# Hybrid block: gated linear attention, linear recurrence, gated merge, routed experts

A Trainium2 kernel in Tile, and a series of changes to it. Each change is traced through the code, then its result is given.

The kernel normalizes 528 tokens (16 meta rows and 512 inputs) in five row tiles, transposes them on the tensor engine and keeps them as a high and a low F32R part in `hnH` and `hnL`. Weights come through the queue `W`: SP loads raw pieces into two `raw_slots`, `prep` splits each cut of a piece into a high and a low part in one of three `hl_slots`, and `dense` multiplies the three products into PSUM. The attention heads, the recurrence and the merge take those weights strictly in the order of `W.seq`, and the expert layer prefetches its own weights into slots that earlier phases give back. All PSUM tiles share eight slots of tag `ps`, and generated semaphore waits order readers and writers of each tile. The start phase and the last output projection are additionally pinned to code order by `manual_schedule`.

## The inputs

The reference program's inputs, by name, type and shape:

~~~text
x: float32 [1, 512, 1024]
meta_tokens: float32 [16, 1024]
norm1_g: float32 [1, 1024]
w_in: float32 [1, 1024, 6144]
hg_lower_bounds: float32 [2, 512]
hg_norm_g: float32 [1, 512]
conv_w: float32 [1, 4, 1024]
conv_b: float32 [1, 1024]
lru_w_r: float32 [1, 8, 128, 128]
lru_b_r: float32 [1, 1024]
lru_w_i: float32 [1, 8, 128, 128]
lru_b_i: float32 [1, 1024]
lru_lambda: float32 [1, 1024]
w_up_a: float32 [1, 512, 1024]
w_up_b: float32 [1, 1024, 1024]
w_out: float32 [1, 1024, 1024]
norm2_g: float32 [1, 1024]
w_group: float32 [1, 1024, 4]
b_group: float32 [1, 4]
w_router: float32 [1, 4, 1024, 8]
b_router: float32 [1, 4, 8]
w_gate: float32 [1, 32, 1024, 512]
w_up: float32 [1, 32, 1024, 512]
w_down: float32 [1, 32, 512, 1024]
final_g: float32 [1024]
~~~

## The kernel

This version passes the check below. Parts that the changes do not touch are left out, as marked.

~~~python
import math
from contextlib import ExitStack
import concourse.bass as bass
import concourse.tile as tile
from concourse import mybir
from concourse._compat import with_exitstack
F32 = mybir.dt.float32
F32R = mybir.dt.float32r
BF16 = mybir.dt.bfloat16
I32 = mybir.dt.int32
U8 = mybir.dt.uint8
U32 = mybir.dt.uint32
AF = mybir.ActivationFunctionType
OP = mybir.AluOpType
AX = mybir.AxisListType
T = 512
M = 16
N = T + M
D = 1024
KD = D // 128
H = 4
NB = 8
NE = 32
FE = 512
CAP = 64
EPS = 1e-6
BIG = 3.0e38
PARTS = ((0, 256), (256, 528))
PARTS4 = ((0, 256), (252, 528))
NLATE = 9
EV1, EV2 = 2, 5
LEVELS = (64, 32, 16, 8, 4, 2, 1)
@with_exitstack
def hybrid_block_kernel(ctx: ExitStack, tc: tile.TileContext, x, meta, norm1_g, w_in, hg_lb,
# ... lines 35 to 38 left out
    PE, ACT, DVE, POOL, SP = nc.tensor, nc.scalar, nc.vector, nc.gpsimd, nc.sync
    x2, out2 = x[0], out[0]
    w_in2, wua, wub, wout2 = w_in[0], w_up_a[0], w_up_b[0], w_out[0]
    const = ctx.enter_context(tc.tile_pool(name="const", bufs=1))
    psum = ctx.enter_context(tc.tile_pool(name="psum", bufs=8, space=bass.MemoryType.PSUM))
    big = ctx.enter_context(tc.tile_pool(name="big", bufs=1))
    misc = ctx.enter_context(tc.tile_pool(name="misc", bufs=1, side="right"))
    dram = ctx.enter_context(tc.tile_pool(name="dram", bufs=1, space=bass.MemoryType.DRAM))
# ... lines 47 to 49 left out
    def add_slots(pool, names):
        for n in names:
            pool_of[n] = pool
            free.append(n)
    def uniq(name):
        seq[0] += 1
        return f"{name}_{seq[0]}"
    def slot(shape, dtype, name):
        s = free.pop(0)
        return pool_of[s].tile(shape, dtype, name=uniq(name), tag=s), s
    def give(*ss):
        free.extend(ss)
    def ms(tag, shape, dtype, name):
        return misc.tile(shape, dtype, name=uniq(name), tag="m" + tag)
    def ps(shape, name, dtype=F32):
        return psum.tile(shape, dtype, name=name, tag="ps")
    def bc_row(ap1d, n):
        return bass.AP(tensor=ap1d.tensor, offset=ap1d.offset, ap=[[0, 128], [1, n]])
    def split(hi, lo, src, he, le):
        if he is ACT:
            ACT.activation(hi, src, AF.Copy)
        else:
            he.tensor_copy(hi, src)
        le.tensor_sub(lo, src, hi.bitcast(F32))
    ident = const.tile([128, 128], F32, name="ident")
    tri = const.tile([128, 128], BF16, name="tri")
    mhalf = const.tile([128, 4], F32, name="mhalf")
    DVE.memset(mhalf, -0.5)
    epsc = const.tile([128, 1], F32, name="epsc")
    DVE.memset(epsc, EPS)
    warm = const.tile([128, 1], F32, name="warm")
    ACT.activation(warm, epsc, AF.Square)
    def rms_scale(dst, ss, n):
        ACT.activation(dst, ss, AF.Identity, scale=1.0 / n, bias=epsc[:dst.shape[0]])
        POOL.tensor_tensor(dst, dst, mhalf[:dst.shape[0], :dst.shape[1]], op=OP.pow)
    add_slots(big, [f"s{i}" for i in range(13)])
    raw_slots = [free.pop(0) for _ in range(2)]
    hl_slots = [free.pop(0) for _ in range(3)]
    cnt = {"raw": 0, "hl": 0}
    def raw_tile(shape, src):
        s = raw_slots[cnt["raw"] % 2]
        cnt["raw"] += 1
        t_ = big.tile(shape, F32, name=uniq("raw"), tag=s)
        srcs = src if isinstance(src, list) else [src]
        n = shape[1] // len(srcs)
        for i, a in enumerate(srcs):
            SP.dma_start(t_[:, n * i:n * i + n], a)
        return t_
    def hl_tile(shape, src, he, le):
        s = hl_slots[cnt["hl"] % 3]
        cnt["hl"] += 1
        t_ = big.tile([shape[0], 2] + list(shape[1:]), F32R, name=f"hl{cnt['hl']}", tag=s)
        split(t_[:, 0], t_[:, 1], src, he, le)
        return t_[:, 0], t_[:, 1]
    class Weights:
        def __init__(self):
            self.seq, self.raw, self.ready = [], [], []
            self.ri = 0
        def columns(self, src, c0, he, le):
            K = src.shape[0]
            self.seq.append((src[:, c0:c0 + 256].rearrange("(k p) c -> p k c", p=128),
                             [128, K // 128, 256], [slice(0, 128), slice(128, 256)], he, le))
        def rows(self, src, r0, he, le):
            n = src.shape[1]
            self.seq.append((src[r0:r0 + 256].rearrange("(k p) c -> p k c", p=128),
                             [128, 2, n], [slice(0, n // 2), slice(n // 2, n)], he, le))
        def blocks(self, srcs, b0, he, le):
            self.seq.append(([src[b0:b0 + 2].rearrange("b i j -> i b j") for src in srcs],
                             [128, 2 * len(srcs), 128], [slice(0, 128)], he, le))
        def load(self):
            if self.ri < len(self.seq):
                src, shape, cuts, he, le = self.seq[self.ri]
                self.ri += 1
                t_ = raw_tile(shape, src)
                self.raw += [(t_[:, :, c], he[i] if isinstance(he, tuple) else he, le) for i, c in enumerate(cuts)]
        def prep(self):
            if not self.raw:
                self.load()
            if self.raw:
                src, he, le = self.raw.pop(0)
                self.ready.append(hl_tile(list(src.shape), src, he, le))
            if len(self.raw) < 2:
                self.load()
        def next(self):
            while len(self.ready) < 1:
                self.prep()
            return self.ready.pop(0)
    W = Weights()
    for h in (0, 2):
        for base in (512, 1024, 0, 1536):
            W.columns(w_in2, base + 128 * h, (POOL, ACT) if (h, base) == (0, 512) else ACT, POOL)
    for b in range(0, NB, 2):
        W.columns(w_in2, 2048 + 128 * b, ACT, POOL)
        W.columns(w_in2, 3072 + 128 * b, ACT, POOL)
        W.blocks([w_r[0], w_i[0]], b, ACT, POOL)
    for j in range(0, KD, 2):
        he = DVE if j else ACT
        W.columns(w_in2, 4096 + 128 * j, he, POOL)
        if 0 < j < KD - 2:
            W.rows(wout2, 128 * (j - 2), DVE, POOL)
        W.columns(wua, 128 * j, he, POOL)
        W.columns(w_in2, 5120 + 128 * j, he, POOL)
        W.columns(wub, 128 * j, he, POOL)
    for j in (KD - 4, KD - 2):
        W.rows(wout2, 128 * j, DVE, POOL)
    def dense(outs, cols_, nk, aH, aL, w_=None):
        wh, wl = w_ or W.next()
        for k in range(nk):
            if k == nk // 2 and len(W.ready) < 2:
                W.prep()
            for w, a in ((wh, aH), (wh, aL), (wl, aH)):
                for o, (c0, c1) in zip(outs, cols_):
                    PE.matmul(o[:, :c1 - c0], w[:, k, :], hsl(a, k, c0, c1),
                              start=(k == 0 and w is wh and a is aH),
                              stop=(k == nk - 1 and w is wl))
            yield
    def proj(all_tokens, use, parts=PARTS, w=None):
        if all_tokens:
            pp = [ps([128, b - a], "pj") for a, b in parts]
            yield from dense(pp, parts, KD, hnH, hnL)
            use(pp)
        else:
            p_ = ps([128, 512], "pj")
            yield from dense([p_], [(M, N)], KD, hnH, hnL, w)
            use(p_)
    def interleave(main, sides, every):
        sides = list(sides)
        n = 0
        for _ in main:
            n += 1
            if sides and n % every == 0:
                g_ = sides.pop(0)
                if next(g_, "end") != "end":
                    sides.append(g_)
        return sides
    def open_tmp(name):
        g_ = tc.tile_pool(name=name, bufs=1, side="right", reuse_waits="tile")
        return g_, g_.__enter__()
    tp, tmp = open_tmp("start")
    jp = tmp.tile([128, 128], I32, name="jp")
    POOL.iota(jp, pattern=[[1, 128]], base=0, channel_multiplier=-1)
    DVE.tensor_scalar(ident, jp, 0.0, None, op0=OP.is_equal)
    DVE.tensor_scalar(tri, jp, 0.0, None, op0=OP.is_gt)
    hnH, hnL, hn_s = [], [], []
    for i in range(2):
        a, s = slot([128, 4, N], F32R, "hnH")
        b, s2 = slot([128, 4, N], F32R, "hnL")
        hnH.append(a)
        hnL.append(b)
        hn_s += [s, s2]
    def hsl(lst, k, a, b):
        return lst[k // 4][:, k % 4, a:b]
    g1row = tmp.tile([1, D], F32, name="g1row")
    ACT.dma_start(g1row, norm1_g)
    ones1 = tmp.tile([1, 128], F32, name="ones1")
    DVE.memset(ones1, 1.0)
    rows = tmp.tile([84, 128], F32, name="rows")
    xt = [tmp.tile([128, D], F32, name="xt", bufs=5) for _ in range(5)]
    for i in (0, 1, 4, 2, 3):
        t_ = xt[i]
        if i == 0:
            SP.dma_start(t_[:M], meta)
            SP.dma_start(t_[M:], x2[:128 - M])
        else:
            SP.dma_start(t_[:min(128, N - 128 * i)], x2[128 * i - M:min(128 * i - M + 128, N - M)])
        if i == 4:
            W.load()
    g1p = [ps([128, 512], "g1p") for _ in range(2)]
    for q in range(2):
        PE.matmul(g1p[q], ones1, g1row[:, 512 * q:512 * q + 512], start=True, stop=True)
    R = {}
    r0 = 0
    for nm, src, n in (("hgg", hg_norm_g[0], 4), ("lb0", hg_lb[0], 4), ("lb1", hg_lb[1], 4),
                       ("cw", conv_w[0].rearrange("a b -> (a b)"), 32), ("cb", conv_b[0], 8),
                       ("br", b_r[0], 8), ("bi", b_i[0], 8), ("lam", lam[0], 8)):
        SP.dma_start(rows[r0:r0 + n], src.rearrange("(a b) -> a b", b=128))
        R[nm] = (r0, r0 + n)
        r0 += n
    rs1, hn1 = {}, {}
    def stats1(i):
        n = min(128, N - 128 * i)
        ss = tmp.tile([128, 1], F32, name="ss1", bufs=5)
        sq = tmp.tile([128, D], F32, name="sq", bufs=1)
        ACT.activation(sq[:n], xt[i][:n], AF.Square, accum_out=ss[:n])
        rs = tmp.tile([128, 1], F32, name="rs1", bufs=5)
        rms_scale(rs[:n], ss[:n], D)
        rs1[i] = rs
    def norm1(i):
        n = min(128, N - 128 * i)
        hn = tmp.tile([128, D], F32, name="hn", bufs=3)
        for q in range(2):
            DVE.scalar_tensor_tensor(hn[:n, 512 * q:512 * q + 512], xt[i][:n, 512 * q:512 * q + 512], rs1[i][:n],
                                     g1p[q][:n], op0=OP.mult, op1=OP.mult)
        hn1[i] = hn
    def columns1(i):
        n = min(128, N - 128 * i)
        c0 = 128 * i
        for q in range(2):
            p = ps([128, 4, 128], "pT")
            for k in range(4):
                PE.transpose(p[:, k, :n], hn1[i][:n, (4 * q + k) * 128:(4 * q + k + 1) * 128], ident[:n, :n])
            ACT.activation(hnH[q][:, :, c0:c0 + n], p[:, :, :n], AF.Copy)
            DVE.tensor_sub(hnL[q][:, :, c0:c0 + n], p[:, :, :n], hnH[q].bitcast(F32)[:, :, c0:c0 + n])
    pp, w2 = {}, []
    def first(j, i, passes=(0, 1, 2)):
        c0, c1 = PARTS[i]
        if (j, i) not in pp:
            pp[j, i] = ps([128, 272], "pj")
        for n in passes:
            w, a = ((0, hnH), (0, hnL), (1, hnH))[n]
            for k in range(KD):
                PE.matmul(pp[j, i][:, :c1 - c0], w2[j][w][:, k], hsl(a, k, c0, c1), start=(k == 0 and n == 0),
                          stop=(k == KD - 1 and n == 2))
    order = tc.manual_schedule(engines={PE.engine, DVE.engine, ACT.engine, POOL.engine})
    order.__enter__()
    stats1(0)
    stats1(1)
    stats1(4)
    norm1(0)
    norm1(1)
    w2.append(W.next())
    columns1(0)
    columns1(1)
    first(0, 0)
    stats1(2)
    norm1(2)
    stats1(3)
    w2.append(W.next())
    columns1(2)
    norm1(3)
    first(1, 0, (0, 1))
    norm1(4)
    columns1(3)
    columns1(4)
    W.prep()
    first(1, 0, (2,))
    first(0, 1)
    first(1, 1)
    order.__exit__(None, None, None)
    pp = [[pp[j, i] for i in range(2)] for j in range(2)]
    cols = const.tile([128, r0], F32, name="cols")
    p = ps([128, 512], "pc")
    PE.transpose(p[:, :r0], rows[:r0], ident[:r0, :r0])
    DVE.tensor_copy(cols, p[:, :r0])
    def col(nm, i=None):
        a, b = R[nm]
        return cols[:, a:b] if i is None else cols[:, a + i:a + i + 1]
    lbt = const.tile([128, 5, 4], F32, name="lbt")
    LB = lbt[:, 0]
# ... lines 299 to 305 left out
    FA, FB, NFA = lbt[:, 1], lbt[:, 2], lbt[:, 3]
# ... lines 307 to 309 left out
    hb = const.tile([128, 16], F32, name="hb")
    DVE.tensor_scalar(hb, cols[:, R["br"][0]:R["bi"][1]], 0.5, None, op0=OP.mult)
    spt = const.tile([128, 6, 8], F32, name="spt")
    C4, NC4, y_, s_, s2_, a_ = (spt[:, i] for i in range(6))
    DVE.tensor_scalar(a_, col("lam"), -1.0, 0.0, op0=OP.mult, op1=OP.max)
    DVE.scalar_tensor_tensor(y_, col("lam"), -1.0, col("lam"), op0=OP.mult, op1=OP.min)
    ACT.activation(y_, y_, AF.Exp)
    DVE.tensor_scalar(s_, y_, 2.0, None, op0=OP.add)
# ... lines 318 to 328 left out
    nln2 = const.tile([128, 2], F32, name="nln2")
# ... lines 330 to 334 left out
    def tw(name, shape=(128, N), dtype=F32):
        return tmp.tile(list(shape), dtype, name=uniq(name), tag="tw", bufs=7)
    rmask = tmp.tile([128, N], F32, name="rmask")
# ... lines 338 to 342 left out
    lmask = tmp.tile([128, 7, 4, 64], U8, name="lmask")
    for li, m in enumerate(LEVELS):
# ... lines 345 to 348 left out
        POOL.affine_select(out=m1, in_=m1, pattern=[[2 * m, nb], [0, m]],
                           compare_op=OP.is_ge, fill=0.0, base=m - 1, channel_multiplier=-1)
        DVE.tensor_copy(lmask[:, li], m1[:, None, :].to_broadcast([128, 4, 64]))
    oaH, s = slot([128, 4, T], F32R, "oaH")
# ... lines 353 to 355 left out
    def use_f(h):
        def f(pp):
            sg = tw("sg")
            kk = tmp.tile([128, N], F32, name="kk", bufs=4)
            for (a, b), p_ in zip(PARTS, pp):
                ACT.activation(sg[:, a:b], p_[:, :b - a], AF.Tanh, scale=0.5)
            DVE.tensor_scalar(kk, sg, NFA[:, h:h + 1], FA[:, h:h + 1], op0=OP.mult, op1=OP.add)
            ACT.activation(sg, sg, AF.Ln, scale=FA[:, h:h + 1], bias=FB[:, h:h + 1])
            G[h] = tmp.tile([128, N], F32, name="g", bufs=4)
            DVE.tensor_tensor_scan(G[h], rmask, sg, 0.0, op0=OP.mult, op1=OP.add)
            Kk[h] = kk
        return f
    def use_q(h):
        def f(p_):
            QT[h] = tmp.tile([128, T], F32, name="qT", bufs=4)
            ACT.activation(QT[h], p_, AF.Copy)
        return f
    def use_v(h):
        def f(pp):
            VT[h] = tmp.tile([128, N], F32, name="vT", bufs=2)
            for (a, b), p_ in zip(PARTS, pp):
                DVE.tensor_copy(VT[h][:, a:b], p_[:, :b - a])
        return f
    def use_og(h):
        def f(p_):
            SO[h] = tmp.tile([128, T], F32, name="so", bufs=2)
            ACT.activation(SO[h], p_, AF.Tanh, scale=0.5)
            POOL.tensor_scalar(SO[h], SO[h], 1.0, 0.5, op0=OP.add, op1=OP.mult)
        return f
    def head_proj(h, kinds):
        for mk, al in kinds:
            for hh in (h, h + 1):
                yield from proj(al, mk(hh))
    FVQ = ((use_f, True), (use_v, True), (use_q, False))
    OG = ((use_og, False),)
    def hgrn_head(h):
        g = G[h]
        kk, qT, vT = Kk[h], QT[h], VT[h]
        gr = g[:, M:]
        E, Z = {}, {}
        def halves(ap, m):
            v_ = ap.rearrange("p (b u i) -> p b u i", u=2, i=m)
            return v_[:, :, 0, :], v_[:, :, 1, :]
        def decay(li):
# ... lines 400 to 404 left out
            if m > 1:
# ... lines 406 to 409 left out
                ACT.activation(e, e, AF.Exp)
            else:
                gL, gU = halves(gr, m)
                DVE.tensor_sub(eU, gU, gL)
                ACT.activation(eU, eU, AF.Exp)
        def weigh(li):
            if li >= len(LEVELS):
                return
            m = LEVELS[li]
            z = Z[li] = tw("z", [128, T])
            zL, zU = halves(z, m)
            eL, eU = halves(E.pop(li), m)
            if m > 1:
                DVE.tensor_mul(zL, halves(kk[:, M:], m)[0], eL)
            else:
                DVE.tensor_copy(zL, halves(kk[:, M:], m)[0])
            DVE.tensor_mul(zU, halves(qT, m)[1], eU)
# ... lines 427 to 433 left out
        v = tmp.tile([128, 5, 128], F32, name="v", bufs=2)
# ... lines 435 to 440 left out
        sc = tmp.tile([128, 4, 128], F32, name="sc", bufs=2)
# ... lines 442 to 448 left out
        qg = tmp.tile([128, T], F32, name="qg", bufs=2)
        ACT.activation(qg, gr, AF.Exp)
        ge = tmp.tile([128, 4], F32, name="gend", bufs=2)
# ... lines 452 to 457 left out
        kt = tmp.tile([128, 4, 128], F32, name="kt", bufs=2)
# ... lines 459 to 465 left out
        S = []
        pl = None
        for li, m in enumerate(LEVELS):
# ... lines 469 to 474 left out
            if li < 4:
# ... lines 476 to 478 left out
                st = tmp.tile([128, 128], F32, name="st", bufs=8)
                if li == 0:
                    DVE.tensor_copy(st, pS)
                else:
                    DVE.scalar_tensor_tensor(st, S[-1], ge[:, li - 1:li], pS,
                                             op0=OP.mult, op1=OP.add)
                S.append(st)
            weigh(li + 2)
            decay(li + 3)
# ... lines 488 to 492 left out
        for c in range(4):
            PE.matmul(po[:, c], qg[:, 128 * c:128 * (c + 1)], S[c], start=True, stop=False)
            PE.matmul(po[:, c], sc[:, c], v[:, c + 1], start=False, stop=True)
        ss = tmp.tile([128, 4], F32, name="ss2", bufs=2)
        sq = tmp.tile([128, 128], F32, name="sq2", bufs=2)
        for c in range(4):
            ACT.activation(sq, po[:, c], AF.Square, accum_out=ss[:, c:c + 1])
        rs = tmp.tile([128, 4], F32, name="rs2", bufs=2)
        rms_scale(rs, ss, 128)
        on = tw("on", [128, 4, 128])
        DVE.tensor_tensor(on, po, rs[:, :, None].to_broadcast([128, 4, 128]), op=OP.mult)
        yield
        yield
        pt = ps([128, 4, 128], "pt")
        for c in range(4):
            PE.transpose(pt[:, c], on[:, c], ident)
        o32 = tw("o32", [128, T])
        DVE.scalar_tensor_tensor(o32, pt.rearrange("p c t -> p (c t)"), col("hgg", h), SO[h],
                                 op0=OP.mult, op1=OP.mult)
        split(oaH[:, h], oaL[:, h], o32, ACT, POOL)
        yield
    def chain(*gs):
        for g_ in gs:
            yield from g_
    run = lambda g_: [None for _ in g_]
    for j in range(2):
        use_f(j)(pp[j])
    run(head_proj(0, FVQ[1:]))
    rest = interleave(chain(head_proj(0, OG), head_proj(2, FVQ)), [hgrn_head(0), hgrn_head(1)], EV1)
    for g_ in rest:
        run(g_)
    obH, obL, ob_s = [], [], []
    def add_ob():
        for lst, nm in ((obH, "obH"), (obL, "obL")):
            t_, s = slot([128, 4, T], F32R, nm)
            lst.append(t_)
            ob_s.append(s)
    add_ob()
    sides = [hgrn_head(2), hgrn_head(3)]
    def end_heads():
        for g_ in sides:
            run(g_)
        sides.clear()
        tp.__exit__(None, None, None)
        late = ctx.enter_context(tc.tile_pool(name="late", bufs=1, side="right", reuse_waits="tile"))
        add_slots(late, [f"t{i}" for i in range(NLATE)])
    def lru():
        L2 = ms("F", [128, 2, N], F32, "l2")
        iv = L2[:, 0]
        tail = None
        gp = tc.tile_pool(name="gelu", bufs=1, reuse_waits="tile")
        pool_of["g"] = gp.__enter__()
        for b0 in range(0, NB, 2):
            bs = (b0, b0 + 1)
            XC = ms("AH"[b0 // 2 % 2], [128, 2, N], F32, "xc")
            RR = ms("C", [128, 2, N], F32, "r")
            TH = ms("D", [128, 2, N], F32, "th")
            GE = (ms("E", [128, 2, T], F32, "ge") if b0 % 4 else
                  pool_of["g"].tile([128, 2, T], F32, name=uniq("ge"), tag="g"))
            XH = {}
            WG = []
            def use_lx(b):
                def f(pp):
                    xc = XC[:, b - b0]
                    for (a, c), p_ in zip(PARTS, pp):
                        ACT.activation(xc[:, a:c], p_[:, p_.shape[1] - (c - a):], AF.Identity,
                                       scale=col("cw", 24 + b), bias=col("cb", b))
# ... lines 560 to 568 left out
            def gates(b):
                xh, i = XH[b], b - b0
                r, th = RR[:, i], TH[:, i]
                for gi, dst in enumerate((r, iv)):
                    pg = [ps([128, 272], "pg") for _ in PARTS]
                    for w, a in ((0, 0), (0, 1), (1, 0)):
                        for (c0, c1), p_ in zip(PARTS, pg):
                            PE.matmul(p_[:, :c1 - c0], WG[w][:, 2 * gi + i], xh[:, a, c0:c1], start=(w == 0 and a == 0), stop=(w == 1))
                    for (c0, c1), p_ in zip(PARTS, pg):
                        ACT.activation(dst[:, c0:c1], p_[:, :c1 - c0], AF.Tanh, scale=0.5, bias=hb[:, 8 * gi + b:8 * gi + b + 1])
                ACT.activation(th, r, AF.Tanh, scale=C4[:, b:b + 1], bias=C4[:, b:b + 1])
                DVE.scalar_tensor_tensor(XC[:, i], iv, 1.0, XC[:, i], op0=OP.add, op1=OP.mult)
            def use_ly(b):
                def f(p_):
                    c, ge = math.sqrt(2 / math.pi), GE[:, b - b0]
                    ACT.activation(ge, p_, AF.Square, scale=math.sqrt(0.044715 * c))
                    DVE.scalar_tensor_tensor(ge, ge, c, p_, op0=OP.add, op1=OP.mult)
                    ACT.activation(ge, ge, AF.Tanh)
                    DVE.scalar_tensor_tensor(ge, ge, 1.0, p_, op0=OP.add, op1=OP.mult)
                return f
# ... lines 589 to 622 left out
        late2 = ctx.enter_context(tc.tile_pool(name="late2", bufs=1, reuse_waits="tile"))
# ... lines 624 to 636 left out
    def tk(lst, t, a=0, b=D):
        return lst[t // 2][:, t % 2, a:b]
    mg_s = [free.pop(0) for _ in range(2)]
    EW = [(w[0].rearrange("e (p k) c -> p e k c", p=128), nk) for w, nk in ((w_gate, 8), (w_up, 8), (w_down, 4))]
    last_p = NE // 2 - 1
    CUTS = [[(e, e + 1, k, k + 4, 0, 512) for k in (0, 4) for e in (0, 1)]] * 2 + \
# ... lines 643 to 654 left out
    nxt = [0]
    def note(tab, t_, s, cut):
        e0, e1, k0, k1, c0, c1 = cut
        for e in range(e0, e1):
            for k in range(k0, k1):
                for c in range(c0, c1, 512):
                    tab[e, k, c] = (t_[:, e - e0, k - k0, c - c0:c - c0 + 512], s)
    def fetch(t_, s, piece):
        m, p, e0, e1, k0, k1, c0, c1 = piece
        SP.dma_start(t_, EW[m][0][:, 2 * p + e0:2 * p + e1, k0:k1, c0:c1])
        note(at.setdefault((m, p), {}), t_, s, piece[2:])
    def prefetch(n=len(pieces)):
        while n and nxt[0] < len(pieces) and free:
            n -= 1
            piece = pieces[nxt[0]]
            nxt[0] += 1
            e0, e1, k0, k1, c0, c1 = piece[2:]
            t_, s = slot([128, e1 - e0, k1 - k0, c1 - c0], F32, "wx")
            fetch(t_, s, piece)
    def weight(tab, e, k, c0):
        return tab[e, k, c0][0]
    def take(m, p):
        tab = at.pop((m, p))
        return tab, sorted({s for _, s in tab.values() if s})
    def gate(dst):
        got = []
        run(proj(False, got.append))
        ACT.activation(dst, got[0], AF.Sigmoid)
    def up(nk, aH, aL):
        p_ = ps([128, 512], "pj")
        run(dense([p_], [(0, T)], nk, aH, aL))
        return p_
    def out_proj(mg):
        for half in range(2):
            wh, wl = W.next()
            W.prep()
            for t in range(4):
                p_ = ps([128, 512], "po2")
                for k in range(2):
                    for a, w in ((0, wh), (0, wl), (1, wh)):
                        PE.matmul(p_, mg[:, a, k, 128 * t:128 * t + 128], w[:, k, :],
                                  start=(k == 0 and a == 0 and w is wh), stop=(k == 1 and a == 1))
                hs = tk(h32, t, 512 * half, 512 * half + 512)
                DVE.tensor_add(hs, hs, p_)
    def merge():
        prev = None
        for jj in range(KD // 2):
            gA = ms("AB"[jj % 2], [128, 2, T], F32, "gA")
            gB = ms("CD"[jj % 2], [128, 2, T], F32, "gB")
            mg = big_or_late(mg_s[jj == KD // 2 - 1], [128, 2, 2, T], F32R, "mg")
            prefetch(1)
            for i in range(2):
                gate(gA[:, i])
            if 0 < jj < KD // 2 - 1:
                out_proj(prev)
            for i in range(2):
                DVE.tensor_mul(gA[:, i], gA[:, i], up(4, [oaH], [oaL]))
            if jj == KD // 2 - 1:
                give(*oa_s)
            for i in range(2):
                gate(gB[:, i])
            if jj == KD // 2 - 1:
                give(*hn_s)
                prefetch()
            else:
                prefetch(1)
            for i in range(2):
                DVE.tensor_mul(gB[:, i], gB[:, i], up(KD, obH, obL))
                DVE.tensor_add(gA[:, i], gA[:, i], gB[:, i])
                split(mg[:, 0, i], mg[:, 1, i], gA[:, i], ACT, POOL)
            prev, before = mg, prev
        return before, prev
    def big_or_late(s, shape, dtype, name):
        return pool_of[s].tile(shape, dtype, name=uniq(name), tag=s)
    mg2, mg = merge()
    g2k = const.tile([128, 8], F32, name="g2k")
    SP.dma_start(g2k, norm2_g[0].rearrange("(p k) -> p k", k=8))
    gf8 = const.tile([8, 128], F32, name="gf8")
    SP.dma_start(gf8, final_g.rearrange("(k p) -> k p", p=128))
    rw = ms("H", [128, 800], F32, "rw")
    wrt = rw[:, :256].rearrange("p (g k e) -> p g k e", g=4, k=8)
    wgr = rw[:, 256:288].rearrange("p (k g) -> p k g", k=8)
    wr = rw[:, 288:].rearrange("p (k e) -> p k e", k=8)
    SP.dma_start(wrt, w_router[0].rearrange("g (p k) e -> p g k e", k=8))
    SP.dma_start(wgr, w_group[0].rearrange("(p k) g -> p k g", k=8))
    brow = const.tile([128, 40], F32, name="brow")
    DVE.memset(brow[:, 4:8], -BIG)
    SP.dma_start(brow[:, :4], bc_row(b_group[0], 4))
    SP.dma_start(brow[:, 8:], bc_row(b_router[0].rearrange("g e -> (g e)"), 32))
    DVE.memset(wr[:, :, 4:8], 0.0)
    DVE.memset(wr[:, :, 40:], 0.0)
    DVE.tensor_mul(wr[:, :, :4], wgr, g2k[:, :, None].to_broadcast([128, 8, 4]))
    for g_ in range(4):
        DVE.tensor_mul(wr[:, :, 8 + 8 * g_:16 + 8 * g_], wrt[:, g_], g2k[:, :, None].to_broadcast([128, 8, 8]))
    iota1 = const.tile([128, CAP], F32, name="iota1")
    POOL.iota(iota1, pattern=[[1, CAP]], base=1, channel_multiplier=0, allow_small_or_imprecise_dtypes=True)
    iotau = const.tile([128, NE], U32, name="iotau")
    POOL.iota(iotau, pattern=[[1, NE]], base=0, channel_multiplier=0)
    onesb = const.tile([128, 128], BF16, name="onesb")
    DVE.memset(onesb, 1.0)
    rt = ms("D", [128, 1020], F32, "rt")
    nrt = [0]
    def rtile(shape):
        n = math.prod(shape)
        nrt[0] += n
        names = "abcd"[:len(shape)]
        return rt[:, nrt[0] - n:nrt[0]].rearrange(f"p ({' '.join(names)}) -> p {' '.join(names)}",
                                                  **dict(zip(names, shape)))
    LG = rtile([4, 40])
    SEL = const.tile([128, 4, NE], BF16, name="SEL")
    TAB = const.tile([128, 4, NE // 2, 12], BF16, name="TAB")
    RS = const.tile([128, 2, 4], F32, name="RS")
    def tt(n, nm, dtype=F32):
        return const.tile([128] + (n if isinstance(n, list) else [n]), dtype, name=nm, bufs=1)
    HD = dram.tile([T, D], F32, name="HD")
    def norm2(t):
        ACT.dma_start(HD[128 * t:128 * t + 128], tk(h32, t))
        sq = ms("E", [128, D], F32, "sqh")
        ACT.activation(sq, tk(h32, t), AF.Square, accum_out=RS[:, 0, t:t + 1])
        rms_scale(RS[:, 1, t:t + 1], RS[:, 0, t:t + 1], D)
    def transposed(t):
        hT = ms("ACFG"[t], [128, 8, 128], F32, "hT")
        hv = tk(h32, t).rearrange("p (j k) -> p k j", k=8)
        for q in range(2):
            p_ = ps([128, 4, 128], "pT")
            for k in range(4):
                PE.transpose(p_[:, k], hv[:, 4 * q + k, :], ident)
            ACT.activation(hT[:, 4 * q:4 * q + 4], p_, AF.Copy)
        return hT
    TV = [[rtile([4, 8]), rtile([4, 8]).bitcast(U32)] for _ in range(2)]
    og, ml, O12 = rtile([4, 4]), rtile([4, 4, 8]), rtile([4, 2, NE])
    def top(vals, t, lvl):
        v, i_ = (a[:, t] for a in TV[lvl])
        DVE.max(v, vals)
        DVE.max_index(i_, v, vals)
        return i_
    lgT, two = rtile([2, 128]), rtile([40])
    DVE.tensor_add(two, ident[:, :40], ident[:, 64:104])
    def logits(t, hT):
        pl = ps([128, 512], "plg")
        for k in range(8):
            u = 64 * (k % 2)
            PE.matmul(pl[u:u + 64, :128], wr[:, k], hT[:, k], start=(k < 2), stop=(k >= 6))
        DVE.tensor_copy(lgT[:, t % 2], pl[:, :128])
        return pl
    def choose(t, pl):
        PE.matmul(pl[:, 128:168], lgT[:, t % 2], two, start=True, stop=True)
        DVE.scalar_tensor_tensor(LG[:, t], pl[:, 128:168], RS[:, 1, t:t + 1], brow, op0=OP.mult, op1=OP.add)
        gi = top(LG[:, t, 0:8], t, 0)
        DVE.tensor_tensor(og[:, t], iotau[:, :4], gi[:, 0:1].to_broadcast([128, 4]), op=OP.not_equal)
        DVE.scalar_tensor_tensor(ml[:, t], og[:, t][:, :, None].to_broadcast([128, 4, 8]), -BIG,
                                 LG[:, t, 8:].rearrange("p (g e) -> p g e", g=4), op0=OP.mult, op1=OP.add)
        ei = top(ml[:, t].rearrange("p g e -> p (g e)"), t, 1)
        DVE.tensor_tensor(O12[:, t], iotau[:, None, :].to_broadcast([128, 2, NE]),
                          ei[:, 0:2][:, :, None].to_broadcast([128, 2, NE]), op=OP.is_equal)
        DVE.tensor_add(SEL[:, t], O12[:, t, 0], O12[:, t, 1])
    def ranks(t, pr):
        for i in range(t + 1):
            PE.matmul(pr[:, t], tri if i == t else onesb, SEL[:, i], start=(i == 0), stop=(i == t))
        DVE.scalar_tensor_tensor(RK[:, t], pr[:, t], 1.0, SEL[:, t], op0=OP.add, op1=OP.mult)
    def weights():
# ... lines 816 to 834 left out
        TV_ = TAB.rearrange("p t a (c i) -> p (t a) c i", i=3)
# ... lines 836 to 839 left out
    def onehots(oh, rk, ts=range(4)):
        for t in ts:
            DVE.tensor_tensor(oh[:, t].rearrange("p (e s) -> p e s", e=2),
                              iota1[:, None, :].to_broadcast([128, 2, CAP]),
                              rk[:, t][:, :, None].to_broadcast([128, 2, CAP]),
                              op=OP.is_equal)
    def by_slot(p, rows):
# ... lines 847 to 849 left out
        sw = const.tile([128, 4], F32, name="sw", bufs=3)
        DVE.tensor_reduce(sw, pw[:, :12].rearrange("p (c i) -> p c i", i=3), axis=AX.X, op=OP.add)
        DVE.tensor_scalar(sw[:, 3:4], sw[:, 3:4], 2.0 * T, None, op0=OP.add)
        if rows:
            idx = const.tile([128, 1], I32, name="idx", bufs=1)
# ... lines 855 to 859 left out
    def token_onehots(i, sw):
        oht = OHT[:, i]
        DVE.tensor_scalar(oht, iotat, sw[:, 3:4], None, op0=OP.is_equal)
        return oht
    def operand():
        xv = XG.rearrange("s (p k) -> s k p", k=8)
        for q in range(2):
            p_ = ps([128, 4, 128], "pxs")
            for k in range(4):
                PE.transpose(p_[:, k], xv[:, 4 * q + k], ident)
            gains(q, p_)
    def gains(q, p_):
        DVE.tensor_tensor(XS[:, 4 * q:4 * q + 4], p_,
                          g2k[:, 4 * q:4 * q + 4][:, :, None].to_broadcast([128, 4, 128]), op=OP.mult)
    def up_proj(w2, name):
        p_ = ps([128, FE], name)
        for k in range(8):
            for e in range(2):
                PE.matmul(p_[CAP * e:CAP * e + CAP], XS[:, k, CAP * e:CAP * e + CAP],
                          weight(w2, e, k, 0), start=(k == 0), stop=(k == 7))
        return p_
    def glu(pg, pu, sw):
        ACT.activation(HG, pg, AF.Silu, scale=sw[:, 2:3])
        DVE.scalar_tensor_tensor(HG, pu, sw[:, 2:3], HG, op0=OP.mult, op1=OP.mult)
    def hidden_T():
        pt = ps([128, 4, 128], "pht")
        hv = HG.rearrange("s (p k) -> s k p", k=4)
        for k in range(4):
            PE.transpose(pt[:, k], hv[:, k], ident)
        ACT.activation(HT, pt.rearrange("p f s -> p (f s)"), AF.Copy)
    def down_steps(p_, w2, half, ks):
        for k in ks:
            for e in range(2):
                PE.matmul(p_[CAP * e:CAP * e + CAP], HT[:, 128 * k + CAP * e:128 * k + CAP * e + CAP],
                          weight(w2, e, k, 512 * half), start=(k == 0), stop=(k == 3))
    def down_proj(w2, half, sw):
        p_ = ps([128, 512], "py")
        down_steps(p_, w2, half, range(4))
        yh = Y[half][:, 0]
        ACT.activation(yh, p_, AF.Copy, scale=sw[:, 0:1])
        DVE.scalar_tensor_tensor(Y[half][:, 1], p_, sw[:, 0:1], yh.bitcast(F32), op0=OP.mult, op1=OP.subtract)
    def combine(oht, half):
        for t in range(4):
            p_ = ps([128, 512], "pcb")
            for i in range(2):
                PE.matmul(p_, oht[:, 128 * t:128 * t + 128], Y[half][:, i],
                          start=(i == 0), stop=(i == 1))
            hs = tk(h32, t, 512 * half, 512 * half + 512)
            DVE.tensor_add(hs, hs, p_)
    def ahead(p):
        onehots(OH, RK[:, :, 2 * p:2 * p + 2])
        return by_slot(p, True)
    give(*ob_s)
    prefetch()
    out_proj(mg2)
    give(mg_s[0], *raw_slots)
    prefetch()
    wo = [W.next() for _ in range(2)]
    order = tc.manual_schedule(engines={PE.engine, DVE.engine})
    order.__enter__()
    hts, pls = [], []
    OHI = ms("B", [128, 1024], F32, "OHI")
    OH = OHI[:, :256].bitcast(BF16).rearrange("p (t s) -> p t s", t=4)
    iotat = OHI[:, 256:768]
    RK = OHI[:, 768:896].rearrange("p (t e) -> p t e", t=4)
    POOL.iota(iotat, pattern=[[1, T]], base=0, channel_multiplier=0, allow_small_or_imprecise_dtypes=True)
    def last(t, half):
        p_ = ps([128, 512], "po2")
        wh, wl = wo[half]
        for k in range(2):
            for a, w in ((0, wh), (0, wl), (1, wh)):
                PE.matmul(p_, mg[:, a, k, 128 * t:128 * t + 128], w[:, k, :],
                          start=(k == 0 and a == 0 and w is wh), stop=(k == 1 and a == 1))
        hs = tk(h32, t, 512 * half, 512 * half + 512)
        DVE.tensor_add(hs, hs, p_)
    def early(t):
        norm2(t)
        hts.append(transposed(t))
    def slots0(t):
        ranks(t, pr)
        onehots(OH0, RK[:, :, 0:2], [t])
    def dispatch(t, half):
        PE.matmul(px[half], OH0[:, t], tk(h32, t, 512 * half, 512 * half + 512), start=(t == 0), stop=(t == 3))
    for t in range(2):
        for half in range(2):
            last(t, half)
    early(0)
    last(2, 0)
    pls.append(logits(0, hts[0]))
    last(2, 1)
    choose(0, pls[0])
    early(1)
    last(3, 0)
    pls.append(logits(1, hts[1]))
    pr = ps([128, 4, NE], "prk")
    OH0 = ms("C", [128, 4, 128], F32, "OH0")
    slots0(0)
    early(2)
    last(3, 1)
    give(mg_s[1], *hl_slots)
    prefetch()
    choose(1, pls[1])
# ... lines 962 to 978 left out
    XG = ms("A", [128, D], F32, "XG")
    ACT.activation(XG[:, :512], px[0], AF.Copy)
    DVE.tensor_copy(XG[:, 512:], px[1])
    XS = ms("C", [128, 8, 128], F32, "XS")
# ... lines 983 to 988 left out
    def feed(m, p, f):
        tab, ss = take(m, p)
        r = f(tab)
        if (m, p) == (2, last_p - 2):
            gfb_s.append(ss.pop())
        give(*ss)
        prefetch()
        return r
    for p in range(last_p + 1):
# ... lines 998 to 1000 left out
        if p == 0:
            OHT = ms("D", [128, 2, 512], F32R, "OHT")
            Y = [ms(c, [128, 2, 512], F32R, "Y") for c in "EF"]
            HG_ = ms("G", [128, 2, 512], F32, "HG")
            HG, HT = HG_[:, 0], HG_[:, 1]
# ... lines 1006 to 1032 left out
        if p == 0:
            rm = const.tile([128, 1], F32, name="rm")
# ... lines 1035 to 1037 left out
            rr = const.tile([1, 8], F32, name="rr")
# ... lines 1039 to 1041 left out
            rounds = const.tile([1, 1], I32, name="rounds")
# ... lines 1043 to 1047 left out
    SS = tt([3, 4], "ssf")
# ... lines 1049 to 1078 left out
    with tc.If(nr > 0):
        XG = ms("A", [128, D], F32, "XG")
# ... lines 1081 to 1122 left out
_INS = ['x', 'meta_tokens', 'norm1_g', 'w_in', 'hg_lower_bounds', 'hg_norm_g', 'conv_w', 'conv_b',
        'lru_w_r', 'lru_b_r', 'lru_w_i', 'lru_b_i', 'lru_lambda', 'w_up_a', 'w_up_b', 'w_out',
        'norm2_g', 'w_group', 'b_group', 'w_router', 'b_router', 'w_gate', 'w_up', 'w_down', 'final_g']
_OUTS = [((1, 512, 1024), 'float32')]
def kernel(**inputs):
# ... lines 1128 to 1134 left out
    for name in _INS:
        a = _np.ascontiguousarray(inputs[name])
        arrays[f"in_{name}_dram"] = a
        args.append(nc.dram_tensor(f"in_{name}_dram", a.shape, _mybir.dt.from_np(a.dtype), kind="ExternalInput").ap())
    for i, (shape, dtype) in enumerate(_OUTS):
        dt = _mybir.dt.from_np(_np.dtype(dtype))
        args.append(nc.dram_tensor(f"out_{i}_dram", shape, dt, kind="ExternalOutput").ap())
# ... lines 1142 to 1147 left out
~~~

## The check

Each version is built for the chip and then run in the instruction-level simulator with its race detector on. The run must end, and the outputs must be finite and agree with the reference within bounds. A version can fail by a data race (a PSUM bank conflict among them), a semaphore race, a deadlock, NaN or inf, wrong values, a read of memory that it has not written, or a refusal by the build. The simulator fills memory that was never written with NaN and refuses most reads of bytes that still belong to an earlier tile. Tile gives a tile its slot at its first write; tiles of one tag take their slots in the order in which the code first writes them, while other ready work may be reordered; a deadlock over slots is found when the kernel is built.

## Change 1, to the kernel above

~~~diff
--- before.py
+++ after.py
@@ -121,7 +121,7 @@
                 src, shape, cuts, he, le = self.seq[self.ri]
                 self.ri += 1
                 t_ = raw_tile(shape, src)
-                self.raw += [(t_[:, :, c], he[i] if isinstance(he, tuple) else he, le) for i, c in enumerate(cuts)]
+                self.raw += [(t_[:, :, c], he, le) for c in cuts]
         def prep(self):
             if not self.raw:
                 self.load()
@@ -137,7 +137,7 @@
     W = Weights()
     for h in (0, 2):
         for base in (512, 1024, 0, 1536):
-            W.columns(w_in2, base + 128 * h, (POOL, ACT) if (h, base) == (0, 512) else ACT, POOL)
+            W.columns(w_in2, base + 128 * h, ACT, POOL)
     for b in range(0, NB, 2):
         W.columns(w_in2, 2048 + 128 * b, ACT, POOL)
         W.columns(w_in2, 3072 + 128 * b, ACT, POOL)
@@ -204,15 +204,16 @@
     ones1 = tmp.tile([1, 128], F32, name="ones1")
     DVE.memset(ones1, 1.0)
     rows = tmp.tile([84, 128], F32, name="rows")
-    xt = [tmp.tile([128, D], F32, name="xt", bufs=5) for _ in range(5)]
-    for i in (0, 1, 4, 2, 3):
-        t_ = xt[i]
+    xt = []
+    for i in range(5):
+        t_ = tmp.tile([128, D], F32, name="xt", bufs=5)
+        xt.append(t_)
         if i == 0:
             SP.dma_start(t_[:M], meta)
             SP.dma_start(t_[M:], x2[:128 - M])
         else:
             SP.dma_start(t_[:min(128, N - 128 * i)], x2[128 * i - M:min(128 * i - M + 128, N - M)])
-        if i == 4:
+        if i == 1:
             W.load()
     g1p = [ps([128, 512], "g1p") for _ in range(2)]
     for q in range(2):
@@ -225,7 +226,7 @@
         SP.dma_start(rows[r0:r0 + n], src.rearrange("(a b) -> a b", b=128))
         R[nm] = (r0, r0 + n)
         r0 += n
-    rs1, hn1 = {}, {}
+    rs1, hn1 = [], []
     def stats1(i):
         n = min(128, N - 128 * i)
         ss = tmp.tile([128, 1], F32, name="ss1", bufs=5)
@@ -233,14 +234,14 @@
         ACT.activation(sq[:n], xt[i][:n], AF.Square, accum_out=ss[:n])
         rs = tmp.tile([128, 1], F32, name="rs1", bufs=5)
         rms_scale(rs[:n], ss[:n], D)
-        rs1[i] = rs
+        rs1.append(rs)
     def norm1(i):
         n = min(128, N - 128 * i)
         hn = tmp.tile([128, D], F32, name="hn", bufs=3)
         for q in range(2):
             DVE.scalar_tensor_tensor(hn[:n, 512 * q:512 * q + 512], xt[i][:n, 512 * q:512 * q + 512], rs1[i][:n],
                                      g1p[q][:n], op0=OP.mult, op1=OP.mult)
-        hn1[i] = hn
+        hn1.append(hn)
     def columns1(i):
         n = min(128, N - 128 * i)
         c0 = 128 * i
@@ -264,7 +265,6 @@
     order.__enter__()
     stats1(0)
     stats1(1)
-    stats1(4)
     norm1(0)
     norm1(1)
     w2.append(W.next())
@@ -274,9 +274,10 @@
     stats1(2)
     norm1(2)
     stats1(3)
+    columns1(2)
     w2.append(W.next())
-    columns1(2)
     norm1(3)
+    stats1(4)
     first(1, 0, (0, 1))
     norm1(4)
     columns1(3)
~~~

The first weight split loses its POOL share, `xt` loads run in index order with `W.load()` after tile 1, `rs1` and `hn1` become appended lists, and the start steps are reordered. Two things are to be checked: whether position `i` in `rs1` and `hn1` holds tile `i`'s data at each use, and whether the three `hn` buffers rotate without a cycle under `manual_schedule`.

`rs1.append(rs)` runs once per `stats1` call, and those calls now stand in the order 0, 1, 2, 3, 4, with `stats1(4)` behind `norm1(3)`. `hn1.append(hn)` runs once per `norm1` call, also 0 to 4. Index `i` in either list is therefore tile `i`, and each entry exists before its use: `norm1(4)` follows `stats1(4)`, and `columns1(2)` follows `norm1(2)`. Tile 4 has 528 - 512 = 16 rows, and only `norm1(4)` reads its scale, for those 16. The tuple branch goes together with `(POOL, ACT)`, its only user, so `he` is always one engine.

`hn` has three buffers. `norm1(3)` takes the buffer of tile 0 and `norm1(4)` that of tile 1; the readers, the transposes in `columns1(0)` and `columns1(1)`, stand before `first(0, 0)` on the pinned PE queue and need neither later tile. The loads of the five `xt` tiles have five buffers and wait for no engine, and `W.load()` after tile 1 supplies both cuts that the two `W.next()` calls split. Every wait points back to an earlier line.

Verdict: it passes the check.

Result: the version passed the check.

## Change 2, on top of change 1

~~~diff
--- before.py
+++ after.py
@@ -136,20 +136,19 @@
             return self.ready.pop(0)
     W = Weights()
     for h in (0, 2):
-        for base in (512, 1024, 0, 1536):
+        for base in (512, 0, 1024, 1536):
             W.columns(w_in2, base + 128 * h, ACT, POOL)
     for b in range(0, NB, 2):
         W.columns(w_in2, 2048 + 128 * b, ACT, POOL)
         W.columns(w_in2, 3072 + 128 * b, ACT, POOL)
         W.blocks([w_r[0], w_i[0]], b, ACT, POOL)
     for j in range(0, KD, 2):
-        he = DVE if j else ACT
-        W.columns(w_in2, 4096 + 128 * j, he, POOL)
+        W.columns(w_in2, 4096 + 128 * j, DVE, POOL)
         if 0 < j < KD - 2:
             W.rows(wout2, 128 * (j - 2), DVE, POOL)
-        W.columns(wua, 128 * j, he, POOL)
-        W.columns(w_in2, 5120 + 128 * j, he, POOL)
-        W.columns(wub, 128 * j, he, POOL)
+        W.columns(wua, 128 * j, DVE, POOL)
+        W.columns(w_in2, 5120 + 128 * j, DVE, POOL)
+        W.columns(wub, 128 * j, DVE, POOL)
     for j in (KD - 4, KD - 2):
         W.rows(wout2, 128 * j, DVE, POOL)
     def dense(outs, cols_, nk, aH, aL, w_=None):
@@ -218,6 +217,48 @@
     g1p = [ps([128, 512], "g1p") for _ in range(2)]
     for q in range(2):
         PE.matmul(g1p[q], ones1, g1row[:, 512 * q:512 * q + 512], start=True, stop=True)
+    def norm1(i):
+        n = min(128, N - 128 * i)
+        t_ = xt[i]
+        ss = tmp.tile([128, 1], F32, name="ss1", bufs=3)
+        sq = tmp.tile([128, D], F32, name="sq", bufs=1)
+        ACT.activation(sq[:n], t_[:n], AF.Square, accum_out=ss[:n])
+        rs = tmp.tile([128, 1], F32, name="rs1", bufs=3)
+        rms_scale(rs[:n], ss[:n], D)
+        hn = tmp.tile([128, D], F32, name="hn", bufs=3)
+        for q in range(2):
+            DVE.scalar_tensor_tensor(hn[:n, 512 * q:512 * q + 512], t_[:n, 512 * q:512 * q + 512], rs[:n],
+                                     g1p[q][:n], op0=OP.mult, op1=OP.mult)
+        return hn
+    def columns1(i, hn):
+        n = min(128, N - 128 * i)
+        c0 = 128 * i
+        for q in range(2):
+            p = ps([128, 4, 128], "pT")
+            for k in range(4):
+                PE.transpose(p[:, k, :n], hn[:n, (4 * q + k) * 128:(4 * q + k + 1) * 128], ident[:n, :n])
+            ACT.activation(hnH[q][:, :, c0:c0 + n], p[:, :, :n], AF.Copy)
+            DVE.tensor_sub(hnL[q][:, :, c0:c0 + n], p[:, :, :n], hnH[q].bitcast(F32)[:, :, c0:c0 + n])
+    for i in range(2):
+        columns1(i, norm1(i))
+    W.prep()
+    W.prep()
+    pp = [[ps([128, 272], "pj") for _ in PARTS] for _ in range(2)]
+    w2 = [W.next() for _ in range(2)]
+    def first(j, i):
+        c0, c1 = PARTS[i]
+        for w, a in ((0, hnH), (0, hnL), (1, hnH)):
+            for k in range(KD):
+                PE.matmul(pp[j][i][:, :c1 - c0], w2[j][w][:, k], hsl(a, k, c0, c1), start=(k == 0 and w == 0 and a is hnH),
+                          stop=(k == KD - 1 and w == 1))
+    first(0, 0)
+    columns1(2, norm1(2))
+    columns1(3, norm1(3))
+    first(1, 0)
+    columns1(4, norm1(4))
+    W.prep()
+    first(0, 1)
+    first(1, 1)
     R = {}
     r0 = 0
     for nm, src, n in (("hgg", hg_norm_g[0], 4), ("lb0", hg_lb[0], 4), ("lb1", hg_lb[1], 4),
@@ -226,68 +267,6 @@
         SP.dma_start(rows[r0:r0 + n], src.rearrange("(a b) -> a b", b=128))
         R[nm] = (r0, r0 + n)
         r0 += n
-    rs1, hn1 = [], []
-    def stats1(i):
-        n = min(128, N - 128 * i)
-        ss = tmp.tile([128, 1], F32, name="ss1", bufs=5)
-        sq = tmp.tile([128, D], F32, name="sq", bufs=1)
-        ACT.activation(sq[:n], xt[i][:n], AF.Square, accum_out=ss[:n])
-        rs = tmp.tile([128, 1], F32, name="rs1", bufs=5)
-        rms_scale(rs[:n], ss[:n], D)
-        rs1.append(rs)
-    def norm1(i):
-        n = min(128, N - 128 * i)
-        hn = tmp.tile([128, D], F32, name="hn", bufs=3)
-        for q in range(2):
-            DVE.scalar_tensor_tensor(hn[:n, 512 * q:512 * q + 512], xt[i][:n, 512 * q:512 * q + 512], rs1[i][:n],
-                                     g1p[q][:n], op0=OP.mult, op1=OP.mult)
-        hn1.append(hn)
-    def columns1(i):
-        n = min(128, N - 128 * i)
-        c0 = 128 * i
-        for q in range(2):
-            p = ps([128, 4, 128], "pT")
-            for k in range(4):
-                PE.transpose(p[:, k, :n], hn1[i][:n, (4 * q + k) * 128:(4 * q + k + 1) * 128], ident[:n, :n])
-            ACT.activation(hnH[q][:, :, c0:c0 + n], p[:, :, :n], AF.Copy)
-            DVE.tensor_sub(hnL[q][:, :, c0:c0 + n], p[:, :, :n], hnH[q].bitcast(F32)[:, :, c0:c0 + n])
-    pp, w2 = {}, []
-    def first(j, i, passes=(0, 1, 2)):
-        c0, c1 = PARTS[i]
-        if (j, i) not in pp:
-            pp[j, i] = ps([128, 272], "pj")
-        for n in passes:
-            w, a = ((0, hnH), (0, hnL), (1, hnH))[n]
-            for k in range(KD):
-                PE.matmul(pp[j, i][:, :c1 - c0], w2[j][w][:, k], hsl(a, k, c0, c1), start=(k == 0 and n == 0),
-                          stop=(k == KD - 1 and n == 2))
-    order = tc.manual_schedule(engines={PE.engine, DVE.engine, ACT.engine, POOL.engine})
-    order.__enter__()
-    stats1(0)
-    stats1(1)
-    norm1(0)
-    norm1(1)
-    w2.append(W.next())
-    columns1(0)
-    columns1(1)
-    first(0, 0)
-    stats1(2)
-    norm1(2)
-    stats1(3)
-    columns1(2)
-    w2.append(W.next())
-    norm1(3)
-    stats1(4)
-    first(1, 0, (0, 1))
-    norm1(4)
-    columns1(3)
-    columns1(4)
-    W.prep()
-    first(1, 0, (2,))
-    first(0, 1)
-    first(1, 1)
-    order.__exit__(None, None, None)
-    pp = [[pp[j, i] for i in range(2)] for j in range(2)]
     cols = const.tile([128, r0], F32, name="cols")
     p = ps([128, 512], "pc")
     PE.transpose(p[:, :r0], rows[:r0], ident[:r0, :r0])
@@ -387,7 +366,7 @@
         for mk, al in kinds:
             for hh in (h, h + 1):
                 yield from proj(al, mk(hh))
-    FVQ = ((use_f, True), (use_v, True), (use_q, False))
+    FQV = ((use_f, True), (use_q, False), (use_v, True))
     OG = ((use_og, False),)
     def hgrn_head(h):
         g = G[h]
@@ -518,8 +497,8 @@
     run = lambda g_: [None for _ in g_]
     for j in range(2):
         use_f(j)(pp[j])
-    run(head_proj(0, FVQ[1:]))
-    rest = interleave(chain(head_proj(0, OG), head_proj(2, FVQ)), [hgrn_head(0), hgrn_head(1)], EV1)
+    run(head_proj(0, FQV[1:]))
+    rest = interleave(chain(head_proj(0, OG), head_proj(2, FQV)), [hgrn_head(0), hgrn_head(1)], EV1)
     for g_ in rest:
         run(g_)
     obH, obL, ob_s = [], [], []
~~~

The start phase is rewritten without `manual_schedule`, q weights and projections move ahead of v, and the `j == 0` merge splits go to DVE. Two things are to be checked: whether the `W.seq` order matches the order in which `FQV` and `OG` consume weights, and whether `g1p`, `pT` and `pj` tiles obtain their eight `ps` slots in first-write order without deadlock.

`W.seq` now holds, for each head pair, the columns at 512, 0, 1024 and 1536, two cuts each. `w2` takes the two cuts at 512 for `use_f`. `head_proj(0, FQV[1:])` then takes two for `use_q` (base 0) and two for `use_v` (1024), `OG` takes 1536, and `head_proj(2, FQV)` repeats 512, 0, 1024 at offset 256. In the version it starts from, `use_v` also got 1024 and `use_q` got 0, so every projection keeps its weights.

The four `pj` tiles are created together, but a slot is held only from the first write. Those writes run: two `g1p`, four `pT`, `pp[0][0]`, four `pT`, `pp[1][0]`, two `pT`, `pp[0][1]`, `pp[1][1]`. The ninth is the first that needs a slot back. A `pT` tile is freed by its ACT copy and DVE subtraction, which wait for nothing later. Up to `norm1(4)`, `g1p` and two `pj` hold four slots; afterwards `g1p` is free and `pj` holds at most four. At least four slots always serve `pT`, so each wait ends.

Verdict: it passes the check.

Result: the version passed the check.

## Change 3, to the kernel above

~~~diff
--- before.py
+++ after.py
@@ -225,7 +225,7 @@
         SP.dma_start(rows[r0:r0 + n], src.rearrange("(a b) -> a b", b=128))
         R[nm] = (r0, r0 + n)
         r0 += n
-    rs1, hn1 = {}, {}
+    rs1, hn1 = [], []
     def stats1(i):
         n = min(128, N - 128 * i)
         ss = tmp.tile([128, 1], F32, name="ss1", bufs=5)
@@ -233,14 +233,14 @@
         ACT.activation(sq[:n], xt[i][:n], AF.Square, accum_out=ss[:n])
         rs = tmp.tile([128, 1], F32, name="rs1", bufs=5)
         rms_scale(rs[:n], ss[:n], D)
-        rs1[i] = rs
+        rs1.append(rs)
     def norm1(i):
         n = min(128, N - 128 * i)
         hn = tmp.tile([128, D], F32, name="hn", bufs=3)
         for q in range(2):
             DVE.scalar_tensor_tensor(hn[:n, 512 * q:512 * q + 512], xt[i][:n, 512 * q:512 * q + 512], rs1[i][:n],
                                      g1p[q][:n], op0=OP.mult, op1=OP.mult)
-        hn1[i] = hn
+        hn1.append(hn)
     def columns1(i):
         n = min(128, N - 128 * i)
         c0 = 128 * i
~~~

The containers `rs1` and `hn1` become lists filled by `append` instead of dictionaries keyed by tile index. Two things are to be checked: whether `hn1[i]` in `columns1` is the tile that `norm1(i)` wrote, and whether `rs1[i]` in `norm1` is the scale that `stats1(i)` computed, given the order of the `stats1` calls.

`hn1.append(hn)` runs in `norm1`, which is called for 0, 1, 2, 3, 4 in that order. Position `i` of `hn1` is therefore tile `i`, and `columns1(i)` transposes the right one.

`rs1.append(rs)` runs in `stats1`, whose calls stand in the order 0, 1, 4, 2, 3. When `norm1(2)` is reached, four calls have been made and `rs1` holds the scales of tiles 0, 1, 4, 2. `rs1[2]` is thus the scale of tile 4. For that tile n = min(128, 528 - 512) = 16, and `rms_scale(rs[:n], ss[:n], D)` writes 16 partitions of its `[128, 1]` tile.

`norm1(2)` has n = 128 and passes `rs1[i][:n]` as the scalar of `DVE.scalar_tensor_tensor`, so it reads partitions 16 to 127, which no instruction has written. `norm1(0)` and `norm1(1)` come before it and index correctly. `norm1(3)` and `norm1(4)` would also take wrong entries, the scales of tiles 2 and 3, but those are fully written and come later. The first fault is the read of `rs1` in `norm1(2)`.

Verdict: it reads memory that it has not written, or goes out of bounds.

Result: the version read memory that it had not written, or went out of bounds.

~~~text
RuntimeError: Attempt to read data for sbuf tensor rs1_135 (id: 33) accessed memory that's partially uninitialized
~~~

## Change 4, on top of change 1

~~~diff
--- before.py
+++ after.py
@@ -143,13 +143,12 @@
         W.columns(w_in2, 3072 + 128 * b, ACT, POOL)
         W.blocks([w_r[0], w_i[0]], b, ACT, POOL)
     for j in range(0, KD, 2):
-        he = DVE if j else ACT
-        W.columns(w_in2, 4096 + 128 * j, he, POOL)
+        W.columns(w_in2, 4096 + 128 * j, DVE, POOL)
         if 0 < j < KD - 2:
             W.rows(wout2, 128 * (j - 2), DVE, POOL)
-        W.columns(wua, 128 * j, he, POOL)
-        W.columns(w_in2, 5120 + 128 * j, he, POOL)
-        W.columns(wub, 128 * j, he, POOL)
+        W.columns(wua, 128 * j, DVE, POOL)
+        W.columns(w_in2, 5120 + 128 * j, DVE, POOL)
+        W.columns(wub, 128 * j, DVE, POOL)
     for j in (KD - 4, KD - 2):
         W.rows(wout2, 128 * j, DVE, POOL)
     def dense(outs, cols_, nk, aH, aL, w_=None):
~~~

The `j == 0` weight columns of the merge phase have their hi part copied by DVE instead of ACT, as for the other values of `j`. Two things are to be checked: whether the `hl_slots` rotation stays free of cyclic waits with these splits on DVE, and whether `DVE.tensor_copy` into the F32R `hi` tile gives the rounding that `le.tensor_sub` relies on.

`hl_tile` takes `hl_slots[cnt["hl"] % 3]`, so a new tile needs the matmuls of the tile three places earlier to be over. `gate` and `up` each complete one `dense` through `run`, and inside it `W.prep` is called at `k == nk // 2` only if `len(W.ready) < 2`. The weight in use plus at most two ready ones make three live tiles for three slots. The displaced tile was multiplied by a previous `dense` or, if it is the last `blocks` tile, by `gates`; those matmuls stand above the split in the code. A DVE copy that waits for its slot waits for PE work above it, and `manual_schedule` pins neither the end of the recurrence nor `merge`.

In `split`, DVE writes `hi` in the F32R half `t_[:, 0]`, and POOL computes `src` minus `hi.bitcast(F32)`. The subtraction reads the stored bits after the copy, so it presumes no particular rounding: whatever the copy drops goes into `lo`. `dense` then adds `wh` with `aH`, `wh` with `aL` and `wl` with `aH`. The same two calls already prepare the columns for j = 2, 4, 6.

Verdict: it passes the check.

Result: the version passed the check.

## Change 5, on top of change 2

~~~diff
--- before.py
+++ after.py
@@ -96,9 +96,10 @@
             SP.dma_start(t_[:, n * i:n * i + n], a)
         return t_
     def hl_tile(shape, src, he, le):
-        s = hl_slots[cnt["hl"] % 3]
+        s = hl_slots.pop(0)
+        hl_slots.append(s)
         cnt["hl"] += 1
-        t_ = big.tile([shape[0], 2] + list(shape[1:]), F32R, name=f"hl{cnt['hl']}", tag=s)
+        t_ = pool_of[s].tile([shape[0], 2] + list(shape[1:]), F32R, name=f"hl{cnt['hl']}", tag=s)
         split(t_[:, 0], t_[:, 1], src, he, le)
         return t_[:, 0], t_[:, 1]
     class Weights:
~~~

`hl_tile` now takes its slot by rotating the `hl_slots` list and draws the tile from `pool_of[s]` instead of indexing by counter into `big`. Two things are to be checked: whether the rotation and `pool_of[s]` give each tile the slot and pool it needs, and whether the list order handed over by `give(mg_s[1], *hl_slots)` lets `prefetch` fill those slots without deadlock.

`hl_slots` starts with three names, and `hl_tile` moves the front one to the back. The n-th call therefore gets the entry that `cnt["hl"] % 3` selected, and the slot of tile n is still that of tile n-3. The three names were taken from `free` after `add_slots(big, [f"s{i}" for i in range(13)])`, so `pool_of[s]` is `big` for each, the pool named before.

What moves is the list itself. `W.seq` gives 16 cuts for the heads, 20 for the recurrence, 32 for the merge columns and 8 for the `wout2` rows, 76 in all, and `wo` takes the last two. Since 76 = 3 * 25 + 1, the list stands rotated by one at `give(mg_s[1], *hl_slots)`, with the slot of the oldest tile in front.

`free` receives the same three names, each once, in another order. `prefetch` pops a name and uses `pool_of[s]` with that tag. The final readers of these weights are the matmuls of `out_proj(mg2)` and `last`, the last being `last(3, 1)`, all above the `give`. Each prefetch DMA into these three slots waits for earlier matmuls.

Verdict: it passes the check.

Result: the version passed the check.

## Change 6, on top of change 1

~~~diff
--- before.py
+++ after.py
@@ -136,7 +136,7 @@
             return self.ready.pop(0)
     W = Weights()
     for h in (0, 2):
-        for base in (512, 1024, 0, 1536):
+        for base in (512, 0, 1024, 1536):
             W.columns(w_in2, base + 128 * h, ACT, POOL)
     for b in range(0, NB, 2):
         W.columns(w_in2, 2048 + 128 * b, ACT, POOL)
~~~

The weight columns at base 0 are queued ahead of those at base 1024 for each head pair. Two things are to be checked: whether the entries that `W.next()` returns match the projections in the order `head_proj` runs them through `FVQ` and `OG`, and whether the `raw_slots` and `hl_slots` rotations still reuse a slot only after its last reader.

`FVQ` is `((use_f, True), (use_v, True), (use_q, False))`, and `dense` takes each weight with `W.next()`, which knows only the order of `W.seq`. The queue now runs 512, 0, 1024, 1536. `w2` takes both cuts at 512 for `use_f`, as intended. `head_proj(0, FVQ[1:])` runs `use_v` for heads 0 and 1 first, and those two calls pop the cuts at base 0. `use_q` then pops the cuts at 1024. In the version it starts from, 1024 went to `use_v` and 0 to `use_q`.

Both cuts are `[128, 8, 128]`, so nothing rejects them. `VT` holds the query projection and `QT` the value projection; `head_proj(2, FVQ)` repeats this at offset 256, while `OG` still meets 1536. In `hgrn_head`, `qT` feeds the decayed scores through `weigh` and `vT` is the content, so exchanging them changes every head's result.

The slot rotations hold: the number, shape and order of `prep` calls are unchanged, so each slot is reused behind the same readers. The fault is in the contents alone, and the output is computed from exchanged projections.

Verdict: it gives wrong values.

Result: the version gave wrong values.

~~~text
output 0 (1, 512, 1024): relative error 1.321e+00 (under 2e-2 is asked for); farthest at (0, 207, 481): -23.53108787536621 for 27.741867065429688
~~~
